# A change to a kernel

A Trainium2 kernel in raw Bass. Each change is traced through the code before it is run; then its result is given, and at the end why.

## The inputs

From the reference program:

~~~python
D_MODEL = 1024
BATCH = 1
SEQ = 256
DEPTH = 1
R_HEADS = 8
R_HEAD_DIM = 64
R_WIDTH = R_HEADS * R_HEAD_DIM
DECAY_LORA = 64
ICLR_LORA = 64
GATE_LORA = 160
LNX_EPS = 64e-5
R_COLS = 3 * R_WIDTH + DECAY_LORA + ICLR_LORA + GATE_LORA
N_Q_HEADS = 8
N_KV_HEADS = 2
GQA = N_Q_HEADS // N_KV_HEADS
HEAD_DIM = 64
N_WIDTH = N_Q_HEADS * HEAD_DIM
KV_WIDTH = N_KV_HEADS * HEAD_DIM
N_COLS = N_WIDTH + 6 * KV_WIDTH + 3 * N_Q_HEADS
CMP_BLOCK = 32
CMP_STRIDE = 16
CMP_HIDDEN = 256
SEL_BLOCK = 64
SEL_TOPK = 16
WINDOW = 512
Q_BLOCK = 128
ROPE_THETA = 500000.0
ROT_DIM = HEAD_DIM // 4
IN_COLS = R_COLS + N_COLS
MIX_WIDTH = R_WIDTH + N_WIDTH
D_FF = ((8 * D_MODEL + 3 * 256 - 1) // (3 * 256)) * 256
NORM_EPS = 1e-6
MASK = -1e30
FORCE = 1e6
DEPTH_2 = 2
CTX_LEN = 256
GRID_W = 64
N_MOD = 9
D_FF_2 = 2816
EPS = 1e-6
NEG_INF = -1e30
NA_HEADS = 4
NA_WIN_H_MAX = 8
NA_WIN_W = 16
NA_QCB = 16
NA_KCB = 32
NA_WIDTH = NA_HEADS * HEAD_DIM
POOL_WINDOWS = (2, 4, 8, 16)
POOL_GROUPS = 4
def setup_inputs(seed=0):
    out = dict(first_inputs(seed))
    for name, value in second_inputs(seed + 1).items():
        if name != "x":
            out[name + "_2"] = value
    return out
def setup_inputs(seed=0):
    import zlib
    import numpy as np
    out = dict(_drawn_inputs(seed))
    spreads = {}
    factors = {'norm_mix': 3.406,
     'w2': 3.703,
     'a0': 3.51,
     'k_k': 3.157,
     'lnx_w': 6.706,
     'lnx_b': 8.0,
     'pe_k': 8.0,
     'bk1': 8.0,
     'pe_v': 2.952,
     'bv1': 8.0,
     'norm_ffn': 3.924,
     'na_rpb_2': 8.0,
     'q_norm_g_2': 8.0,
     'k_norm_g_2': 8.0}
    for name, (base, spread) in spreads.items():
        noise = np.random.default_rng([zlib.crc32(name.encode()), seed]).standard_normal(out[name].shape)
        drawn = base * np.exp(spread * noise) if base else spread * noise
        out[name] = __import__('jax').numpy.asarray(drawn.astype(out[name].dtype))
    for name, factor in factors.items():
        out[name] = (out[name] * factor).astype(out[name].dtype)
    return out
~~~

## The kernel

This version passes the check below. Parts that the changes do not touch are left out, as marked.

~~~python
from contextlib import ExitStack
import math
import numpy as np
import concourse.bass as bass
from concourse import mybir
F32 = mybir.dt.float32
F32R = mybir.dt.float32r
I32 = mybir.dt.int32
ALU = mybir.AluOpType
ACT = mybir.ActivationFunctionType
AX_X = mybir.AxisListType.X
P = 128
D = 1024
KT = D // P
S = 256
T2 = 2 * S
# ... lines 17 to 22 left out
HD = 64
NEG = -1e30
RING = 3
HEAD_K = KT // 2
# ... lines 27 to 29 left out
CH = KT * 2 * P
DECAY = math.exp(-0.5)
SCALE = HD ** -0.5
CHUNK = 64
# ... lines 34 to 39 left out
    at, n = {}, 0
    for name, w in names:
        at[name] = (n, w)
# ... lines 43 to 45 left out
    at, n = const_layout()
# ... lines 47 to 120 left out
    at, n = {}, 0
    for name, w in names:
        at[name] = (n, w)
# ... lines 124 to 126 left out
VAT, VN = vec_layout()
M_G2, M_G2T, M_LORA, M_CK2, M_CV2, M_POOL = 0, 512, 1024, 1536, 1792, 1920
MN = 1920 + 2 * 2 * P
def counts(names):
    return {n: i + 1 for i, n in enumerate(names)}
def one(ap):
    return ap.unsqueeze(1)
def wait(eng, sem, v):
    if not isinstance(v, int) or v > 0:
        eng.wait_ge(sem, v)
def chunk_loop(eng, base, n, body, lead=0, unroll=False):
# ... lines 138 to 146 left out
        rest = 0
# ... lines 148 to 156 stand in the diff
PAIRED = [a for first, n, _ in BATCHES for a in range(first, first + n - 1, 2)]
IN_TILES = (12, 4, 6, 0, 2, 8, 10, 18, 14, 16, 20, 22)
IN_SHIFTED = 7
IN2 = (4, 5, 6, 3, 2, 1, 0)
class Product:
    def __init__(self, base, raw0, name, n, kt, mt, tokens, kind, first=0, tile0=0, ada=0, ada_at=(), inner=(0, 0)):
        self.base, self.name, self.n, self.kt, self.mt = base, name, n, kt, mt
        self.tokens, self.kind, self.first = tokens, kind, first
        self.ahead = None
        self.norm = None
        self.squares = None
        self.tile0 = tile0
        self.ada0, self.ada_at = ada, ada_at
        self.inner = inner
        self.size = kt * mt * P
        self.end = base + n
        self.raw0 = raw0
    def ada(self, k):
        return self.ada0 + self.ada_at.index(k)
    def place(self, k):
        return self.raw0 + k + sum(a <= k for a in self.ada_at) + (self.inner[1] if k >= self.inner[0] else 0)
    def loaded(self, k, r=0, back=0):
        x = self.place(k) - back
        return x // RING + r, x % RING
# ... lines 181 to 183 left out
    def add(name, n, kt, mt, tokens, kind, first=0, tile0=0, ada_at=(), ):
        base = out[-1].end if out else 0
# ... lines 186 to 192 left out
    def add_gu(name, tokens, half, ada_at=()):
# ... lines 194 to 200 left out
    for half in range(2):
# ... lines 202 to 204 left out
        for half in range(2):
# ... lines 206 to 210 left out
        for half in range(2):
# ... lines 212 to 223 left out
        p.norm = n
    for p, n in zip(projs, ["0.1", "1.1"]):
        p.norm = n
# ... lines 227 to 233 left out
    for pr in products:
# ... lines 235 to 243 left out
def program(nc, dram, out):
    ctx = ExitStack()
    cursor = [16512]
    def place(name, shape, dt, off=None):
        n = int(np.prod(shape[1:])) * 4
        if off is None:
            off = cursor[0]
            cursor[0] += (n + 31) // 32 * 32
        return nc.alloc_sbuf_tensor_at(name, shape, dt, offset=off)
    def sem(name):
        return ctx.enter_context(nc.semaphore(name))
    h = place("h", [P, KT, T2], F32)
    at_a = cursor[0]
    a_hi = place("a_hi", [P, KT, T2], F32R)
    a_lo = place("a_lo", [P, KT, T2], F32R)
# ... lines 259 to 261 left out
    raw = [place(f"raw{i}", [P, CH], F32) for i in range(RING)]
    at_w = cursor[0]
    w_hi = [place(f"w_hi{i}", [P, CH], F32R) for i in range(RING)]
    w_lo = [place(f"w_lo{i}", [P, CH], F32R) for i in range(RING)]
    consts = place("consts_sb", [P, CN], F32)
    vecs = place("vecs_sb", [P, VN], F32)
# ... lines 268 to 272 left out
    half_gate = place("half_gate", [P, LAYERS, 2, KT, 2], F32)
# ... lines 274 to 279 stand in the diff
    first_rs = place("first_rs", [P, S], F32)
    first_gain = place("first_gain", [P, KT], F32)
    sd = place("sd", [P, 8], F32)
    head_sd = place("head_sd", [P, 16], F32)
    rn = place("rn", [P, 40], F32)
    unshift = place("unshift", [P, 15], F32)
    at_sq = cursor[0]
    ctx_sq = place("ctx_sq", [P, S], F32)
# ... lines 288 to 293 stand in the diff
    p1 = place("p1", [P, 25, S], F32, at_f)
    direct = [place(f"direct{i}", [P, CH], F32, at_f + 28672 + 4 * CH * i) for i in range(2)]
    p2 = place("p2", [P, 14, T2], F32, at_f)
    psum = ctx.enter_context(nc.psum_tensor("ps", [P, 8, 512], F32))
    ps = [psum[:, i, :] for i in range(8)]
    def con(name, lo=0, hi=None):
        o, w = CAT[name]
        return consts[:, o + lo:o + (w if hi is None else hi)]
# ... lines 302 to 308 stand in the diff
    landed = [sem(f"landed{i}") for i in range(RING)]
    hi_ready = sem("hi_ready")
    lo_ready = sem("lo_ready")
    chunk_mult = sem("chunk_mult")
    chunk_drained = sem("chunk_drained")
# ... lines 314 to 316 left out
    unshift_ready = sem("unshift_ready")
# ... lines 318 to 322 left out
    sq_ready = sem("sq_ready")
    sq_added = sem("sq_added")
    sq_cleared = sem("sq_cleared")
    res_drained = sem("res_drained")
    head_lo = sem("head_lo")
# ... lines 328 to 331 left out
    ms_ready = sem("ms_ready")
    sd_ready = sem("sd_ready")
    inv_ready = sem("inv_ready")
    rs_ready = sem("rs_ready")
    nrm_ready = sem("nrm_ready")
    ahi_ready = sem("ahi_ready")
    a_ready = sem("a_ready")
# ... lines 339 to 341 left out
    silu_c_ready = sem("silu_c_ready")
# ... lines 343 to 356 left out
    products = plan()
# ... lines 358 to 360 left out
    for pr in products:
# ... lines 362 to 366 left out
    def source(pr, i):
        if pr.kind == "proj1":
            return dram[pr.name][IN_TILES[i] // 2]
        if pr.kind == "proj2":
            return dram[pr.name][IN2[i]]
        return dram[pr.name][bass.ds(pr.first + i, 1)].rearrange("a p f -> p (a f)") if not isinstance(i, int) \
            else dram[pr.name][pr.first + i]
# ... lines 374 to 378 left out
    a_norms = [k for k in norms if k != "final2"]
    def split_hi(act, c, at, slot, size):
        turn, b = at
        act.wait_ge(landed[b], 16 * (turn + 1))
        wait(act, chunk_mult, c - RING + 1)
        nc.scalar.activation(w_hi[slot][:, 0:size], raw[b][:, 0:size], ACT.Copy).then_inc(hi_ready, 1)
    def split_lo(dve, c, at, slot, size, cols=None, done=None):
        turn, b = at
        dve.wait_ge(hi_ready, c + 1)
        cols = slice(0, size) if cols is None else cols
        nc.vector.tensor_tensor(w_lo[slot][:, cols], raw[b][:, cols], w_hi[slot][:, cols].bitcast(F32),
                                ALU.subtract).then_inc(lo_ready if done is None else done, 1)
    def multiply(pe, pr, c, slot, banks, lhs, rhs, start=True, stop=True, before=None):
        pe.wait_ge(lo_ready, c + 1)
        wait(pe, chunk_drained, c - RING + 1)
        for m in range(pr.mt):
            for k in range(pr.kt):
                if before is not None:
                    before(m, k)
                w1, w2 = lhs(slot, m, k)
                a1, a2 = rhs(k)
                nc.tensor.matmul(banks[m], w1, a1, start=start and k == 0, stop=False)
                nc.tensor.matmul(banks[m], w1, a2, start=False, stop=False)
                last = nc.tensor.matmul(banks[m], w2, a1, start=False, stop=stop and k == pr.kt - 1)
        last.then_inc(chunk_mult, 1)
    def by_cols(kt, width):
        def lhs(slot, m, k):
            o = k * width + m * P
            return w_hi[slot][:, o:o + P], w_lo[slot][:, o:o + P]
# ... lines 408 to 411 left out
    def bank(slot, m, n):
        return ps[2 * slot + m][:, 0:n]
    def multiply_ada_half(pe, at, b, half):
        turn, slot = at
# ... lines 416 to 427 left out
        turn, slot = at
# ... lines 429 to 437 left out
        turn, slot = pr.loaded(0)
# ... lines 439 to 455 left out
        to = 2 * a
# ... lines 457 to 462 left out
    def early_ada(pe, n=1):
        for _ in range(n):
            a = early[0]
            first, _, bk = next(b for b in reversed(BATCHES) if b[0] <= a)
            x = early_at + a
            at, half = (x // RING, x % RING), (a - first) % 2
            if a - half in PAIRED:
                multiply_ada_half(pe, at, ps[bk][:, 64 * (a - half - first):64 * (a - half - first) + P], half)
            else:
                multiply_ada(pe, at, ps[bk][:, 64 * (a - first):64 * (a - first + 1)])
            early[0] += 1
# ... lines 474 to 484 left out
    def stream_drain(dve, a):
        drain_ada(dve, a, 1, ps[6][:, 0:64], flat(mx[:])[:, 0:64])
    def inner_ada(pe, l, a):
        pr = inners[l]
        multiply_ada_half(pe, pr.loaded(pr.inner[0], 0, pr.inner[1] - a), ps[6 + a // 2 % 2][:, S:S + P], a % 2)
    def inner_drain(dve, l, o):
        pr = inners[l]
# ... lines 492 to 497 left out
    def whole_key(key):
        return key in feeds and whole(feeds[key])
    def tokens_of(pr, i):
        if pr.kind == "proj2" and pr.name != "w_in_0" and IN2[i] not in (1, 2, 6):
            return S
        return pr.tokens
# ... lines 504 to 506 left out
        key, c = pr.norm, pr.base
        lhs = by_part if pr.kind == "gu" else by_cols(pr.kt, pr.mt * P)
# ... lines 509 to 544 left out
    def pe_third_by_halves(pe, pr, lhs):
# ... lines 546 to 548 left out
        for w, cols in halves(pr.norm):
            for k in range(KT):
                pe.wait_ge(a_ready, unit(pr.norm, k, w))
                for m in range(pr.mt):
                    o = ps[2 * (c % RING) + m][:, cols]
                    w1, w2 = lhs(c % RING, m, k)
                    a1, a2 = a_hi[:, k, cols], a_lo[:, k, cols]
                    nc.tensor.matmul(o, w1, a1, start=k == 0, stop=False)
# ... lines 557 to 562 stand in the diff
        if pr.kind == "down":
# ... lines 564 to 570 left out
        first = 0
# ... lines 572 to 574 left out
                pe.wait_ge(shift_split, 2)
# ... lines 576 to 610 stand in the diff
                n = tokens_of(pr, i)
# ... lines 612 to 614 left out
                multiply(pe, pr, c, c % RING, [bank(c % RING, m, n) for m in range(2)], lhs,
                         lambda k: (a_hi[:, k, 0:n], a_lo[:, k, 0:n]),
                         before=lambda m, k: k or pe_second(pe, pr, i, m))
# ... lines 618 to 624 left out
        def body(c, slot, k, r, before=None):
# ... lines 626 to 634 left out
        if pr.kind in ("down", "res"):
# ... lines 636 to 638 left out
    def second_steps(pr, split, evac, hook, early=lambda: None):
# ... lines 640 to 651 left out
        at, q = (pr, i + 2) if i + 2 < pr.n else (pr.ahead, i + 2 - pr.n)
        return pr.base + i + 2, at.loaded(q), (pr.base + i + 2) % RING, at.size
    def staged(eng, pr, split, evac, chained, evac_ada=None, hi=False):
# ... lines 655 to 686 left out
        if pr.ahead is not None:
            if not soon:
                split(c + 1, pr.ahead.loaded(0), (c + 1) % RING, pr.ahead.size)
# ... lines 690 to 695 stand in the diff
            lead=0 if pr.norm is None else RING, unroll=context_ahead(pr, 0))
        for i in (pr.n - 2, pr.n - 1):
            body(pr.base + i, (pr.base + i) % RING, i, two_behind(pr, i))
    def staged_two_ahead(eng, pr, split, evac, hi=False):
# ... lines 700 to 703 left out
        ahead = [] if pr.ahead is None else [0, 1]
# ... lines 705 to 714 left out
    def square_buffer(pr, slot, m):
        i = (slot - pr.base) % RING
        return gu[(pr.mt * i + m) % RING]
# ... lines 718 to 720 left out
    def act_product(act, pr):
        t = pr.tokens
        def split(c, at, slot, size):
            split_hi(act, c, at, slot, size)
        def evac(c, slot, i):
            if pr.squares is not None:
                for m in range(pr.mt):
# ... lines 728 to 737 left out
                    last.then_inc(sq_ready, 1)
# ... lines 739 to 743 left out
# ... lines 744 to 753 stand in the diff
                return
            if pr.kind == "proj2" and i == 0:
                n = tokens_of(pr, 0)
                for m in range(2):
                    act.wait_ge(scaled_ready, 2 * scaled_keys.index(pr.norm) + m + 1)
                    for w in range(n // S):
                        cols = slice(w * S, (w + 1) * S)
# ... lines 761 to 798 left out
        if whole(pr):
            def body(c, slot, i, behind):
# ... lines 801 to 806 stand in the diff
            staged(act, pr, split, evac, chained[pr.base], hi=True)
    def add_square(dve, key, q, b, t):
        dve.wait_ge(sq_ready, KT * norm_serial(key) + q + 1)
        wait(dve, sq_added, added_before(key) + q)
        nc.vector.tensor_tensor(silu_g[:, 0:t], silu_g[:, 0:t], b[:, 0:t], ALU.add).then_inc(sq_added, 1)
    def dve_product(dve, pr, step, gate=None):
        t = pr.tokens
        def split(c, at, slot, size):
            split_lo(dve, c, at, slot, size)
# ... lines 816 to 834 left out
        def evac(c, slot, i):
# ... lines 836 to 857 left out
            if pr.kind == "proj2" and i == 0:
# ... lines 859 to 861 left out
                dve.wait_ge(scaled_ready, 2 * scaled_keys.index(pr.norm) + 2)
                for m in range(2):
                    for w in range(n // S):
                        x = p2[:, 8 + m, w * S:(w + 1) * S]
                        last = nc.vector.tensor_scalar(x, x, lift[:, m, w:w + 1], vcol("q_g", l), ALU.add, ALU.mult)
# ... lines 867 to 884 stand in the diff
# ... lines 885 to 929 left out
        if pr.squares is not None:
            nc.vector.memset(silu_g[:, 0:sq_cols(pr)], 0.0).then_inc(sq_cleared, 1)
            dve.wait_ge(sq_cleared, norm_serial(pr.squares) + 1)
            if pr.kind == "down" and leads(pr.squares) and pr.squares != "0.0":
# ... lines 934 to 939 stand in the diff
            staged(dve, pr, split, evac, chained[pr.base], lambda a: stream_drain(dve, a))
    squared = {pr.squares: pr for pr in products if pr.squares is not None}
    ress = [pr for pr in products if pr.kind == "res"]
    projs = [pr for pr in products if pr.kind == "proj2"]
# ... lines 944 to 950 stand in the diff
        return sum(norms[k][1] // S + (k == "ffn") - (k == "0.0") for k in list(norms)[:norm_serial(key)])
# ... lines 952 to 955 left out
    def rs_bank(w):
        return ps[6 + w][:, w * S:(w + 1) * S]
    def norm_serial(key, a=False):
# ... lines 959 to 965 stand in the diff
            return vcol(name, i)
        if key == "0.0" and w == 0:
            return first_gain[:, k:k + 1]
        l, n = int(key[0]), int(key[2])
        return gmod[:, l, n, k, w:w + 1]
    def halves(key):
        t = norms[key][1]
        if "." not in key:
            return [(0, slice(0, t))]
        return [(w, slice(w * S, (w + 1) * S)) for w in range(t // S)]
# ... lines 976 to 981 left out
    def leads(key):
        return key in lead_keys
# ... lines 984 to 990 left out
        return (lead_res_hi, lead_res_lo) if key in after_res else (a_hi, a_lo)
# ... lines 992 to 994 left out
        if pr.squares in ("0.2", "1.2") and i < 2:
# ... lines 996 to 1005 left out
        first, second = lead_tiles(key)
# ... lines 1007 to 1062 left out
        return max(unit(key, k, w) for w in range(n))
    def nrm_tile(key, k):
        return nrm[:, k % HEAD_K if key in after_res else k]
    def splits_left(key, low=False):
        pr = feeds.get(key)
# ... lines 1068 to 1070 left out
        return [(pr.base + i, pr.loaded(i), (pr.base + i) % RING, pr.size) for i in range(done, 2 if whole(pr) else RING)]
# ... lines 1072 to 1089 stand in the diff
            nc.scalar.activation(a_hi[:, :, S:S + 2], shift_c[:, :, 0:2], ACT.Copy).then_inc(shift_split, 1)
        if key.startswith("final") or whole_key(key):
            return
        for k, parts in unit_order(key):
            if leads(key) and key not in after_res:
                if k < KT - 1:
                    act.wait_ge(lead_used, (KT - 1) * lead_keys.index(key) + k + 1)
                else:
                    act.wait_ge(chunk_mult, feeds[key].base + 1)
            for w, c in parts:
                act.wait_ge(nrm_ready, unit(key, k, w))
                if "." in key:
                    nc.scalar.activation(a_hi[:, k, c], nrm_tile(key, k)[:, c], ACT.Identity,
# ... lines 1103 to 1111 stand in the diff
        if key in alone:
# ... lines 1113 to 1116 left out
            return nc.tensor.matmul(ps[7][:, j:j + 1], sq, mean, start=start, stop=stop, skip_group_check=True)
# ... lines 1118 to 1123 stand in the diff
                last = column(j, silu_g[:, x * P:(x + 1) * P], j == 0, not summed_last(key))
            if key == "ffn":
                pe.wait_ge(ctx_squared, 1)
                for j in range(2):
# ... lines 1128 to 1134 stand in the diff
        def spread_first():
            pe.wait_ge(inv_ready, n + 1)
            if key == "0.0":
                spread(ps[6], 0, slice(S, S + P))
                spread(ps[6], 1, slice(S + P, T2)).then_inc(turned_ready, 1)
        def spread_all():
            if key == "0.0":
                pe.wait_ge(first_rms, 3)
            for w, _ in own_halves(key):
                for j in range(2):
                    last = spread(rs_bank(w), (4 if key == "0.0" else 2 * w) + j, slice(j * P, (j + 1) * P))
                last.then_inc(rs_ready, 1)
            if key == "ffn":
# ... lines 1148 to 1153 stand in the diff
            pe_lead(pe, feeds[key], {at[0]: [sums], at[1]: [spread_first, spread_all]})
        else:
            sums()
            spread_first()
            spread_all()
# ... lines 1159 to 1169 stand in the diff
        inverse = nc.vector.reciprocal(sd[:, 0:columns(key)], sd[:, 0:columns(key)])
        inverse.then_inc(inv_ready, 1)
        if key == "0.0":
            dve.wait_ge(inv_ready, n + 1)
# ... lines 1174 to 1185 left out
        nh = len(own_halves(key))
        def lower(k, parts=None):
            for w, c in parts or own_halves(key):
                dve.wait_ge(ahi_ready, unit(key, k, w))
                if "." in key:
                    nc.vector.scalar_tensor_tensor(a_lo[:, k, c], nrm_tile(key, k)[:, c], shift(key, k, w),
                                                   a_hi[:, k, c].bitcast(F32), ALU.add,
                                                   ALU.subtract).then_inc(a_ready, 1)
# ... lines 1194 to 1215 stand in the diff
        if by_halves(key):
            for part in halves(key):
                w, c = part
                dve.wait_ge(rs_ready, spreads_before(key) + w + 1)
# ... lines 1220 to 1233 left out
        if key in alone:
# ... lines 1235 to 1293 left out
    cos1 = place("cos1", [P, S], F32)
# ... lines 1295 to 1297 left out
    shift_c = place("shift_c", [P, KT, 32], F32, at_pos)
# ... lines 1299 to 1307 left out
    aa = h[:, 4:8, S:T2]
# ... lines 1309 to 1313 left out
    th = temp("th", [P, 3, S], at_f + 25 * K1)
# ... lines 1315 to 1365 left out
    sines_ready = sem("sines_ready")
# ... lines 1367 to 1373 stand in the diff
        step(nc.vector.tensor_scalar(cos1[:], cos1[:], con("freq"), None, ALU.mult))
        step(nc.vector.tensor_scalar(sin1[:], cos1[:], 1.0 / (2 * math.pi), MAGIC, ALU.mult, ALU.add))
        step(nc.vector.tensor_scalar(sin1[:], sin1[:], MAGIC, None, ALU.subtract))
# ... lines 1377 to 1388 stand in the diff
    x_ready = sem("x_ready")
# ... lines 1390 to 1452 left out
    rw_act = sem("rw_act")
    rw_pe = sem("rw_pe")
    RD = counts(["cum", "kinv", "kk", "brk", "tokin"] + ["tok1", "tok3", "bonus", "tok5", "tok7"]
# ... lines 1456 to 1462 stand in the diff
                + ["ysq", "ysd"])
# ... lines 1464 to 1501 left out
    def pe_ahead(pe, k):
# ... lines 1503 to 1522 left out
        elif k == 11:
# ... lines 1524 to 1526 left out
            pe.wait_ge(chunk_drained, 10)
# ... lines 1528 to 1538 stand in the diff
            last.then_inc(rw_act, 1)
        elif k == 4:
            act.wait_ge(rw_pe, RP["zw"])
# ... lines 1542 to 1552 stand in the diff
        elif k == 11:
            act_part(act, 0)
    def dve_ahead(dve, k):
        V = nc.vector
        dve.wait_ge(chunk_drained, k + 1)
# ... lines 1558 to 1734 left out
        A = nc.scalar.activation
# ... lines 1736 to 1772 left out
    def pe_rwkv(pe):
# ... lines 1774 to 1794 left out
# ... lines 1795 to 1802 stand in the diff
                if e >= 3:
                    pe.wait_ge(rw_dve if (e - 3) % 2 else rw_act, (RD if (e - 3) % 2 else RA)[f"tok{e - 3}"])
# ... lines 1805 to 1811 left out
        half = [slice(0, HD), slice(HD, P)]
# ... lines 1813 to 1997 left out
                j.col, j.tile, j.tok = i * P, 4 + m, mixed_at("first")
# ... lines 1999 to 2039 left out
        slot = (score_slot(key) + j % 2) % RING
# ... lines 2041 to 2199 left out
        first = EARLY_JOBS
# ... lines 2201 to 2453 left out
        for at, v, b in ((4, 2, 7), (5, 0, 7), (6, 1, 6)):
# ... lines 2455 to 2576 left out
        at = 2 if l == 0 else 1
# ... lines 2578 to 2584 left out
    flow += [("norm", "final2")]
# ... lines 2586 to 2593 stand in the diff
                sp.dma_start(raw[b][:], dram["w_ada"][a]).then_inc(landed[b], 16)
# ... lines 2595 to 2602 left out
        for pr in products:
            def free(k, r, back, pr=pr):
                x = pr.place(k) - back - RING
                if x >= 0:
                    for s, v in freed_by[x]:
# ... lines 2608 to 2613 stand in the diff
                        b = pr.loaded(k, r, pr.inner[1] - a)[1]
                        load_ada(sp, b, pr.ada0 + a, a % 2 if pr.inner[1] > 1 else None)
                if k in pr.ada_at:
                    free(k, r, 1)
                    b = pr.loaded(k, r, 1)[1]
                    sp.dma_start(raw[b][:], dram["w_ada"][pr.ada(k)]).then_inc(landed[b], 16)
# ... lines 2620 to 2629 stand in the diff
# ... lines 2630 to 2652 left out
    def _(pool):
        pool.wait_ge(ctx_loaded, 16)
        square_ctx(pool)
        for l in range(LAYERS):
            pool.wait_ge(chunk_drained, projs[l].base + 4)
# ... lines 2658 to 2667 stand in the diff
# ... lines 2668 to 2670 left out
            elif kind == "attend":
# ... lines 2672 to 2689 stand in the diff
# ... lines 2690 to 2696 left out
    def _(dve):
        made = [0]
        def step(ins):
            made[0] += 1
            ins.then_inc(dve_step, 1)
            dve.wait_ge(dve_step, made[0])
        for i, v in enumerate((1e-6, 64e-5, 1e-6 * 2.0 ** -20)):
# ... lines 2704 to 2721 stand in the diff
# ... lines 2722 to 2816 left out
    dram = {k[3:]: nc.dram_tensor(k, v.shape, mybir.dt.from_np(v.dtype), kind="ExternalInput").ap()
            for k, v in arrays.items()}
# ... lines 2819 to 2823 left out
~~~

## The check

Each version is built for the chip and then run in the instruction-level simulator with its race detector on. The run must end, and the outputs must be finite and agree with the reference within bounds. A version can fail by a data race, a semaphore race, a deadlock, NaN or inf, wrong values, a read of memory that it has not written, or a refusal by the build. The simulator fills memory that was never written with NaN and refuses most reads of bytes that still belong to an earlier tile. The race detector takes semaphore waits and drains, with what follows from them, as order. Queue order serves between TensorE's matmuls and transposes, except in the row-tile case below; on another engine it does not order a compute instruction's write after an earlier compute instruction's read, whatever the distance. It also counts as data races, when nothing orders them, two engines on one PSUM bank and 32-partition quadrant, reads included; two matmuls from different row tiles of one tiling mode into one bank and quadrant; and two Pool instructions in which different Q7 cores both read or both write the same 16 partitions, the cores being counted from each operand's start partition. A wait on an engine's compute instruction covers its earlier compute instructions. Most reads of SBUF or PSUM bytes last written under another tensor's name are refused, padding included.

## Change 1, to the kernel above

~~~diff
--- before.py
+++ after.py
@@ -148,9 +148,9 @@
     for k in range(lead + rest * RING, n):
         body(base + k, (base + k) % RING, k, 0)
 ADA = N_MOD * KT // 2
-BATCHES = [(4, 5, 3), (9, 8, 3), (17, 3, 7)]
+BATCHES = [(3, 6, 3), (9, 8, 3), (17, 3, 7)]
 EARLY = 20
-AHEAD_AT = (3, 8, 9, 10)
+AHEAD_AT = (3, 8, 10)
 AHEAD = len(AHEAD_AT)
 INNER = {"w_out": (1, 8), "w_out_0": (2, 24), "w_out_1": (2, 10), "w_gu": (2, 1), "w_gu1_0": (2, 1), "w_in_0": (2, 1),
          "w_gu2_0": (2, 1), "w_gu1_1": (2, 1), "w_in_1": (2, 1)}
@@ -274,6 +274,7 @@
     silu_c = place("silu_c", [P, KT, 32], F32)
     eps = place("eps", [P, 4], F32)
     warm = place("warm", [P, 1], F32)
+    warm_silu = place("warm_silu", [P, 1], F32)
     at_rt = cursor[0]
     rt = place("rt", [P, T2], F32)
     at_rs = cursor[0]
@@ -288,6 +289,8 @@
     at_silu = cursor[0]
     silu_g = place("silu_g", [P, T2], F32)
     gu = [place(f"gu{i}", [P, T2], F32) for i in range(RING)]
+    in_rs = place("in_rs", [P, S], F32, at_a + 4 * (KT * T2 - S))
+    in_tmp = [place(f"in_tmp{m}", [P, S], F32, at_a + 4 * (KT * T2 + m * T2 + S)) for m in range(2)]
     nrm = place("nrm", [P, KT, T2], F32, at_f)
     lead_res_hi = place("lead_res_hi", [P, KT, T2], F32R, at_f + 8192)
     lead_res_lo = place("lead_res_lo", [P, KT, T2], F32R, at_f + 24576)
@@ -302,7 +305,13 @@
     def vcol(name, i=0, n=1, rows=slice(0, P)):
         o = VAT[name][0] + i
         return vecs[rows, o:o + n]
-    x_loaded = sem("x_loaded")
+    x_loaded = [sem(f"x_loaded{i}") for i in range(2)]
+    vecs_loaded = sem("vecs_loaded")
+    head_landed = sem("head_landed")
+    head_hi = sem("head_hi")
+    in_hi = sem("in_hi")
+    in_lo = sem("in_lo")
+    in_scaled = sem("in_scaled")
     consts_loaded = sem("consts_loaded")
     tables_loaded = sem("tables_loaded")
     mats_loaded = sem("mats_loaded")
@@ -557,6 +566,39 @@
                     nc.tensor.matmul(o, w1, a2, start=False, stop=False)
                     last = nc.tensor.matmul(o, w2, a1, start=False, stop=k == KT - 1)
         last.then_inc(chunk_mult, 1)
+    def pe_first_chunks(pe, pr, lhs, rhs):
+        sums, spread_first, spread_all = pe_norm(pe, "mix")
+        def second(m, k):
+            if (m, k) == (0, HEAD_K):
+                pe.wait_ge(lo_ready, 2)
+            if (m, k) == (1, 2):
+                sums()
+        def third(m, k):
+            if (m, k) == (0, 2):
+                spread_first()
+                spread_all()
+        def products_of(c, m, k):
+            w1, w2 = lhs(c, m, k)
+            a1, a2 = rhs(k)
+            nc.tensor.matmul(bank(c, m, S), w1, a1, start=k == 0, stop=False)
+            nc.tensor.matmul(bank(c, m, S), w1, a2, start=False, stop=False)
+            return nc.tensor.matmul(bank(c, m, S), w2, a1, start=False, stop=k == KT - 1)
+        for k in range(KT):
+            pe.wait_ge(in_lo, k + 1)
+            if k == 0:
+                pe.wait_ge(head_lo, 1)
+            if k == HEAD_K:
+                pe.wait_ge(lo_ready, 1)
+            for m in range(2):
+                last = products_of(0, m, k)
+        last.then_inc(chunk_mult, 1)
+        pe.wait_ge(head_lo, 2)
+        for m in range(2):
+            for k in range(KT):
+                second(m, k)
+                last = products_of(1, m, k)
+        last.then_inc(chunk_mult, 1)
+        multiply(pe, pr, 2, 2, [bank(2, m, S) for m in range(2)], lhs, rhs, before=third)
     def pe_product(pe, pr):
         t = pr.tokens
         lhs = by_part if pr.kind == "gu" else by_cols(pr.kt, pr.mt * P)
@@ -576,35 +618,9 @@
         elif leads(pr.norm):
             pe_second_chunk(pe, pr, lhs)
             first = 2
-        elif pr.norm is not None:
+        elif pr.norm == "mix":
+            pe_first_chunks(pe, pr, lhs, rhs)
             first = RING
-            if pr.norm == "mix":
-                pe.wait_ge(head_lo, 2)
-            else:
-                pe.wait_ge(lo_ready, pr.base + 2)
-            wait(pe, chunk_drained, pr.base)
-            serial = units_before(pr.norm)
-            nh = len(halves(pr.norm))
-            for i, ks in [(i, [k]) for k in range(HEAD_K) for i in (0, 1)] + [(2, range(HEAD_K))] \
-                    + [(i, range(HEAD_K, KT)) for i in range(RING)]:
-                if i == 2 and ks[0] == 0:
-                    pe.wait_ge(lo_ready, pr.base + RING)
-                slot = (pr.base + i) % RING
-                n = tokens_of(pr, i)
-                for m in range(pr.mt):
-                    for k in ks:
-                        a1, a2 = a_hi[:, k, 0:n], a_lo[:, k, 0:n]
-                        w1, w2 = lhs(slot, m, k)
-                        o = bank(slot, m, n)
-                        if i == 0 and m == 0:
-                            pe.wait_ge(ahi_ready, serial + nh * (k + 1))
-                        nc.tensor.matmul(o, w1, a1, start=k == 0, stop=False)
-                        nc.tensor.matmul(o, w2, a1, start=False, stop=False)
-                        if i == 0 and m == 0:
-                            pe.wait_ge(a_ready, serial + nh * (k + 1))
-                        last = nc.tensor.matmul(o, w1, a2, start=False, stop=k == KT - 1)
-                if ks[-1] == KT - 1:
-                    last.then_inc(chunk_mult, 1)
         if pr.kind == "proj2":
             for i in range(first, pr.n):
                 c = pr.base + i
@@ -690,6 +706,28 @@
             if pr.ahead.norm and not soon:
                 split(c + 2, pr.ahead.loaded(1), (c + 2) % RING, pr.ahead.size)
         evac(c, c % RING, pr.n - 1)
+    def in_split(pr, split, q):
+        at, i = (pr, q) if q < pr.n else (pr.ahead, q - pr.n)
+        split(pr.base + q, at.loaded(i), (pr.base + q) % RING, at.size)
+    def act_in(pr, split, evac):
+        for i in range(pr.n):
+            if i < RING:
+                in_split(pr, split, i + RING)
+            elif i > RING and i + 2 <= pr.n:
+                in_split(pr, split, i + 2)
+            evac(pr.base + i, (pr.base + i) % RING, i)
+    def dve_in(pr, split, evac, evac_ada, between):
+        for i in range(pr.n):
+            if i in pr.ada_at and i > RING:
+                evac_ada(pr.ada(i))
+            if i > RING + 1 and i + 2 <= pr.n:
+                in_split(pr, split, i + 2)
+            evac(pr.base + i, (pr.base + i) % RING, i)
+            if i <= RING:
+                in_split(pr, split, i + RING)
+            if i == 1:
+                evac_ada(pr.ada(RING))
+            between(i)
     def staged_whole(eng, pr, body):
         chunk_loop(eng, pr.base, pr.n - 2, lambda c, slot, k, r: body(
             c, slot, k + RING * r, (c + 2, pr.loaded(k + 2, r), (slot + 2) % RING, pr.size)),
@@ -744,10 +782,10 @@
             if pr.kind in ("proj1", "tail1"):
                 at = i if pr.kind == "proj1" else IN_SHIFTED
                 if at < IN_SHIFTED or pr.kind == "tail1":
-                    act.wait_ge(chunk_mult, c + 1)
                     for m in range(pr.mt):
                         j = IN_TILES[i] + m if pr.kind == "proj1" else 24
-                        nc.scalar.activation(p1[:, j, :], ps[2 * slot + m][:, 0:S], ACT.Identity,
+                        act.wait_ge(in_scaled, 2 * at + m + 1)
+                        nc.scalar.activation(p1[:, j, :], in_tmp[m][:], ACT.Identity,
                                              scale=unshift[:, min(j, 14):min(j, 14) + 1]).then_inc(unshifted, 1)
                 if pr.kind == "proj1":
                     act_ahead(act, i, c)
@@ -801,6 +839,8 @@
                 split(*behind)
                 evac(c, slot, i)
             staged_whole(act, pr, body)
+        elif pr.kind == "proj1":
+            act_in(pr, split, evac)
         elif two_ahead(pr):
             staged_two_ahead(act, pr, split, evac, hi=True)
         else:
@@ -867,18 +907,23 @@
                 last.then_inc(chunk_drained, 1)
                 return
             dve.wait_ge(chunk_mult, c + 1)
+            shifted = pr.kind == "tail1" or pr.kind == "proj1" and i < IN_SHIFTED
+            if shifted:
+                for m in range(pr.mt):
+                    nc.vector.tensor_tensor(in_tmp[m][:], ps[2 * slot + m][:, 0:S], in_rs[:],
+                                            ALU.mult).then_inc(in_scaled, 1)
             for m in range(pr.mt):
                 j = pr.mt * i + m
                 b = ps[2 * slot + m]
                 if pr.kind in ("proj1", "tail1"):
                     tile = IN_TILES[i] + m if pr.kind == "proj1" else 24
-                    if pr.kind == "tail1" or i < IN_SHIFTED:
+                    if shifted:
                         dve.wait_ge(unshifted, (2 * i if pr.kind == "proj1" else 2 * IN_SHIFTED) + m + 1)
-                        last = nc.vector.scalar_tensor_tensor(p1[:, tile, 1:S], b[:, 0:S - 1],
+                        last = nc.vector.scalar_tensor_tensor(p1[:, tile, 1:S], in_tmp[m][:, 0:S - 1],
                                                               vcol("mu", min(tile, 14)), p1[:, tile, 1:S],
                                                               ALU.mult, ALU.add)
                     else:
-                        last = nc.vector.tensor_copy(p1[:, tile, :], b[:, 0:S])
+                        last = nc.vector.tensor_tensor(p1[:, tile, :], b[:, 0:S], in_rs[:], ALU.mult)
                 elif pr.kind == "proj2":
                     n = tokens_of(pr, i)
                     j = 2 * IN2[i] + m
@@ -934,6 +979,8 @@
                 copy_shift(dve, pr.squares)
         if whole(pr):
             staged_whole(dve, pr, evac_whole)
+        elif pr.kind == "proj1":
+            dve_in(pr, split, evac, lambda a: stream_drain(dve, a), lambda i: dve_tables(dve, step, i))
         elif two_ahead(pr):
             staged_two_ahead(dve, pr, split, evac)
         else:
@@ -944,7 +991,7 @@
     def sq_cols(pr):
         return T2 if pr.squares == "0.0" else pr.tokens
     def summed_last(key):
-        return 1 if key == "mix" else 0 if leads(key) else squared[key].mt
+        return 0 if key == "mix" or leads(key) else squared[key].mt
     def added_before(key):
         return sum(KT - summed_last(k) for k in list(norms)[:norm_serial(key)])
     def spreads_before(key):
@@ -959,7 +1006,7 @@
         keys = a_norms if a else list(norms)
         return keys.index(key)
     def units_before(key):
-        return sum(KT * len(halves(k)) for k in a_norms[:a_norms.index(key)] if not whole_key(k))
+        return sum(KT * len(halves(k)) for k in a_norms[:a_norms.index(key)] if k != "mix" and not whole_key(k))
     def gain(key, k, w):
         if "." not in key:
             name, i = {"mix": ("norm_mix", k), "ffn": ("norm_ffn", k), "final2": ("final_g", k)}[key]
@@ -1072,18 +1119,12 @@
     def act_norm(act, key):
         n = norm_serial(key)
         left = splits_left(key)
-        if key == "mix":
-            for k in range(KT):
-                wait(act, sq_added, k - RING + 1)
-                nc.scalar.activation(gu[k % RING][:, 0:S], h[:, k, 0:S], ACT.Square).then_inc(sq_ready, 1)
-            c, at, slot, size = left[0]
-            split_hi(act, c, at, slot, size)
         act.wait_ge(ms_ready, n + 1)
         nc.scalar.activation(sd[:, 0:columns(key)], ps[7][:, 0:columns(key)], ACT.Sqrt, bias=eps[:, 0:1]).then_inc(sd_ready, 1)
         if key == "0.0":
             act.wait_ge(first_rms, 1)
             nc.scalar.activation(sd[:, 4:6], sd[:, 6:8], ACT.Sqrt, bias=eps[:, 0:1]).then_inc(first_rms, 1)
-        for c, at, slot, size in left[1:-1] if key == "mix" else left:
+        for c, at, slot, size in left:
             split_hi(act, c, at, slot, size)
         if key == "1.2":
             act.wait_ge(chunk_mult, feeds[key].base)
@@ -1103,9 +1144,52 @@
                                          bias=shift(key, k, w)).then_inc(ahi_ready, 1)
                 else:
                     nc.scalar.activation(a_hi[:, k, c], nrm_tile(key, k)[:, c], ACT.Copy).then_inc(ahi_ready, 1)
-            if key == "mix" and k == HEAD_K - 1:
-                c, at, slot, size = left[-1]
-                split_hi(act, c, at, slot, size)
+    def act_half(act, c, half):
+        cols = slice(CH // 2 * half, CH // 2 * (half + 1))
+        act.wait_ge(landed[c] if half else head_landed, 16 if half else 16 * (c + 1))
+        nc.scalar.activation(w_hi[c][:, cols], raw[c][:, cols], ACT.Copy).then_inc(hi_ready if half else head_hi, 1)
+    def act_root(act):
+        pr = products[0]
+        for half in range(2):
+            act_half(act, 0, half)
+            act.wait_ge(x_loaded[half], 16)
+            for k in range(HEAD_K * half, HEAD_K * (half + 1)):
+                nc.scalar.activation(a_hi[:, k, 0:S], h[:, k, 0:S], ACT.Copy,
+                                     scale=gain("mix", k, 0)).then_inc(in_hi, 1)
+        for half in range(2):
+            act_half(act, 1, half)
+        for k in range(KT):
+            wait(act, sq_added, k - RING + 1)
+            nc.scalar.activation(gu[k % RING][:, 0:S], h[:, k, 0:S], ACT.Square).then_inc(sq_ready, 1)
+        split_hi(act, 2, pr.loaded(2), 2, pr.size)
+        act.wait_ge(ms_ready, 1)
+        nc.scalar.activation(sd[:, 0:2], ps[7][:, 0:2], ACT.Sqrt, bias=eps[:, 0:1]).then_inc(sd_ready, 1)
+    def dve_half(dve, c, half):
+        cols = slice(CH // 2 * half, CH // 2 * (half + 1))
+        dve.wait_ge(hi_ready if half else head_hi, c + 1)
+        nc.vector.tensor_tensor(w_lo[c][:, cols], raw[c][:, cols], w_hi[c][:, cols].bitcast(F32),
+                                ALU.subtract).then_inc(lo_ready if half else head_lo, 1)
+    def dve_root(dve, step):
+        pr = products[0]
+        nc.vector.memset(silu_g[:, 0:S], 0.0).then_inc(sq_cleared, 1)
+        nc.vector.tensor_scalar(unshift[:], vcol("mu", 0, 15), -1.0, 1.0, ALU.mult, ALU.add).then_inc(unshift_ready, 1)
+        for half in range(2):
+            dve_half(dve, 0, half)
+            for k in range(HEAD_K * half, HEAD_K * (half + 1)):
+                dve.wait_ge(in_hi, k + 1)
+                nc.vector.scalar_tensor_tensor(a_lo[:, k, 0:S], h[:, k, 0:S], gain("mix", k, 0),
+                                               a_hi[:, k, 0:S].bitcast(F32), ALU.mult,
+                                               ALU.subtract).then_inc(in_lo, 1)
+        for half in range(2):
+            dve_half(dve, 1, half)
+        dve.wait_ge(sq_cleared, 1)
+        for k in range(KT):
+            add_square(dve, "mix", k, gu[k % RING], S)
+        split_lo(dve, 2, pr.loaded(2), 2, pr.size)
+        dve.wait_ge(sd_ready, 1)
+        nc.vector.reciprocal(sd[:, 0:2], sd[:, 0:2]).then_inc(inv_ready, 1)
+        dve.wait_ge(rs_ready, 1)
+        step(nc.vector.tensor_copy(in_rs[:], rs_bank(0)))
     def pe_norm(pe, key):
         n, t = norm_serial(key), norms[key][1]
         mean = con("ones")[:, 0:1]
@@ -1118,6 +1202,8 @@
         def spread(b, j, cols):
             return nc.tensor.transpose(b[:, cols], sd[:, j:j + 1].to_broadcast([P, P]), con("ident"))
         def sums():
+            if key == "mix":
+                pe.wait_ge(consts_loaded, 16)
             tiles = [(0, 0), (1, 1), (4, 2), (5, 3)] if key == "0.0" else [(j, j) for j in range(t // P)]
             pe.wait_ge(sq_added, added_before(key) + KT - summed_last(key))
             for j, x in tiles:
@@ -1128,7 +1214,7 @@
                     last = column(2 + j, ctx_sq[:, j * P:(j + 1) * P], False, True)
             for m in range(summed_last(key)):
                 pe.wait_ge(sq_ready, KT * (n + 1) - summed_last(key) + m + 1)
-                b = gu[(KT - 1) % RING] if key == "mix" else square_buffer(squared[key], (squared[key].end - 1) % RING, m)
+                b = square_buffer(squared[key], (squared[key].end - 1) % RING, m)
                 for j, x in tiles:
                     last = column(j, b[:, x * P:(x + 1) * P], False, m == summed_last(key) - 1)
             last.then_inc(ms_ready, 1)
@@ -1148,6 +1234,8 @@
                 for j in range(2):
                     last = spread(rs_bank(1), 2 + j, slice(j * P, (j + 1) * P))
                 last.then_inc(rs_ready, 1)
+        if key == "mix":
+            return sums, spread_first, spread_all
         if leads(key):
             at = (FIRST_SUMS_AT, FIRST_SPREAD_AT) if key == "0.0" else \
                 (WHOLE_SUMS_AT, WHOLE_SPREAD_AT) if whole_key(key) else (SUMS_AT, SPREAD_AT)
@@ -1159,11 +1247,6 @@
     def dve_norm(dve, key, step):
         n, t = norm_serial(key), norms[key][1]
         left = splits_left(key, True)
-        if key == "mix":
-            nc.vector.memset(silu_g[:, 0:t], 0.0).then_inc(sq_cleared, 1)
-            dve.wait_ge(sq_cleared, 1)
-            for k in range(KT - 1):
-                add_square(dve, key, k, gu[k % RING], t)
         if whole_key(key):
             split_lo(dve, *left[0])
         dve.wait_ge(sd_ready, n + 1)
@@ -1194,22 +1277,16 @@
                 else:
                     nc.vector.tensor_tensor(a_lo[:, k, c], nrm_tile(key, k)[:, c], a_hi[:, k, c].bitcast(F32),
                                             ALU.subtract).then_inc(a_ready, 1)
-        if key == "mix":
-            split_lo(dve, *left[0], slice(0, CH // 2), head_lo)
         for k in range(0 if by_halves(key) or whole_key(key) else KT):
             for w, c in own_halves(key):
                 if k == 0:
                     dve.wait_ge(rs_ready, spreads_before(key) + w + 1)
                 nc.vector.scalar_tensor_tensor(nrm_tile(key, k)[:, c], h[:, k, c], gain(key, k, w), rs_bank(w),
                                                ALU.mult, ALU.mult).then_inc(nrm_ready, 1)
-            if key == "mix" and k == 0:
-                split_lo(dve, *left[1], slice(0, CH // 2), head_lo)
-            if nh == 2 or k == 0 and key != "mix":
+            if nh == 2 or k == 0:
                 lower(k)
-            elif k > 1 or key == "mix" and k:
+            elif k > 1:
                 lower(k - 1)
-            if key == "mix" and k in (1, 2):
-                split_lo(dve, *left[k - 1], slice(CH // 2, CH), lo_ready)
             if k == HEAD_K:
                 for c, at, slot, size in left[-1:]:
                     split_lo(dve, c, at, slot, size)
@@ -1367,7 +1444,14 @@
     TWO_PI_HI, TWO_PI_MID = 6.28125, 2029.0 / 2 ** 20
     TWO_PI_LO = 2 * math.pi - TWO_PI_HI - TWO_PI_MID
     MAGIC = 1.5 * 2 ** 23
-    def dve_tables(dve, step):
+    def dve_tables(dve, step, i):
+        if i == 7:
+            dve.wait_ge(sines_ready, 2)
+            step(nc.vector.tensor_tensor(cos1[:], rt[:, 0:S], rt[:, 0:S], ALU.mult))
+            step(nc.vector.tensor_scalar(cos1[:], cos1[:], -2.0, 1.0, ALU.mult, ALU.add))
+            nc.vector.memset(shift_c[:], 0.0)
+        if i != 6:
+            return
         dve.wait_ge(pos_loaded, 16)
         dve.wait_ge(tables_loaded, 16)
         step(nc.vector.tensor_copy(cos1[:], pos_i[:]))
@@ -1377,12 +1461,7 @@
         for part in (TWO_PI_HI, TWO_PI_MID, TWO_PI_LO):
             step(nc.vector.scalar_tensor_tensor(cos1[:], sin1[:], -part, cos1[:], ALU.mult, ALU.add))
         nc.vector.tensor_scalar(cos1[:], cos1[:], 3.1415925, -3.1415925, ALU.min, ALU.max).then_inc(angle_ready, 1)
-        dve.wait_ge(sines_ready, 2)
-        step(nc.vector.tensor_tensor(cos1[:], rt[:, 0:S], rt[:, 0:S], ALU.mult))
-        step(nc.vector.tensor_scalar(cos1[:], cos1[:], -2.0, 1.0, ALU.mult, ALU.add))
     def act_tables(act):
-        nc.scalar.activation(silu_c[:, :, 0:2], vcol("c", 0, 16).rearrange("p (k w) -> p k w", w=2),
-                             ACT.Silu).then_inc(silu_c_ready, 1)
         act.wait_ge(angle_ready, 1)
         nc.scalar.activation(sin1[:], cos1[:], ACT.Sin).then_inc(sines_ready, 1)
         nc.scalar.activation(rt[:, 0:S], cos1[:], ACT.Sin, scale=0.5).then_inc(sines_ready, 1)
@@ -1456,7 +1535,7 @@
                 + ["a16t.0", "a16.0", "a16t.1", "gram1.0", "a16.1", "gram1.1"]
                 + [f"{n}.{i}" for n in ("gram2", "t0", "t1", "t2", "td", "nt", "x1", "tinv", "qv") for i in range(2)]
                 + ["u.0", "s.0", "u.1", "s.1", "u.2", "s.2", "y.0", "u.3", "y.1", "yc", "yinv", "yscaled", "yout"])
-    RA = counts(["lat", "krsq", "sigw", "aa", "kksqrt", "glat", "exps", "gcopy"] + [f"tok{e}" for e in (0, 2, 4, 6)]
+    RA = counts(["lat", "sigw", "krsq", "aa", "kksqrt", "glat", "exps", "gcopy"] + [f"tok{e}" for e in (0, 2, 4, 6)]
                 + [f"{n}.{i}" for i in range(2) for n in ("pw2", "pw2t")] + [f"w1.{i}" for i in range(2)]
                 + [f"{n}.{i}" for i in range(2) for n in ("pw4", "pw4t")]
                 + [f"{n}.{i}" for n in ("pw8t", "tdt", "n", "n2t", "p") for i in range(2)]
@@ -1528,11 +1607,11 @@
             pe_cmp(pe, 0)
     def act_ahead(act, k, c):
         A = nc.scalar.activation
-        if k == 1:
+        if k == 0:
             act.wait_ge(chunk_drained, 1)
-            A(th[0:HD, 0, :], p1[0:HD, 12, :], ACT.Tanh)
-            A(th[:, 1, :], p1[:, 13, :], ACT.Sigmoid).then_inc(rw_act, 1)
-        elif k == 3:
+            A(th[:, 1, :], p1[:, 13, :], ACT.Sigmoid)
+            A(th[0:HD, 0, :], p1[0:HD, 12, :], ACT.Tanh).then_inc(rw_act, 1)
+        elif k == 5:
             act.wait_ge(chunk_drained, 3)
             for m in range(4):
                 last = A(rin[:, m, :], k_t[:, m, :], ACT.Square, scale=vcol("k_k", m))
@@ -1542,11 +1621,12 @@
             for m in range(4):
                 last = A(sig[:, m, :], half_tiles(6, m), ACT.Sigmoid, bias=vcol("w0", m))
             last.then_inc(rw_act, 1)
-        elif k == 6:
             act.wait_ge(rw_pe, RP["za"])
             for m in range(4):
                 last = A(aa[:, m, :], half_tiles(6, m), ACT.Sigmoid, bias=vcol("a0", m))
             last.then_inc(rw_act, 1)
+        elif k == 6:
+            act_tables(act)
         elif k == 8:
             act.wait_ge(rw_pe, RP["kkss"])
             A(head_sd[:], ps[7][:, 0:16], ACT.Sqrt).then_inc(rw_act, 1)
@@ -1795,8 +1875,9 @@
         e = 0
         for src in (v_t, ar[:, :, 0, :], kk[:], aa):
             for i in range(2):
+                if e in (2, 4):
+                    early_ada(pe)
                 if e == 4:
-                    early_ada(pe)
                     pe_cmp_out(pe)
                 if e == 1:
                     pe.wait_ge(rw_act, RA["gcopy"])
@@ -2586,8 +2667,14 @@
     block = ctx.enter_context(nc.Block())
     @block.sync
     def _(sp):
-        sp.dma_start(h[:, :, 0:S], dram["x"][:, :, 0:S]).then_inc(x_loaded, 16)
-        sp.dma_start(vecs[:], dram["vecs"]).then_inc(consts_loaded, 16)
+        first, n = products[0], CH // 2
+        sp.dma_start(vecs[:], dram["vecs"]).then_inc(vecs_loaded, 16)
+        sp.dma_start(raw[0][:, 0:n], source(first, 0)[:, 0:n]).then_inc(head_landed, 16)
+        sp.dma_start(h[:, 0:HEAD_K, 0:S], dram["x"][:, 0:HEAD_K, 0:S]).then_inc(x_loaded[0], 16)
+        sp.dma_start(raw[0][:, n:CH], source(first, 0)[:, n:CH]).then_inc(landed[0], 16)
+        sp.dma_start(h[:, HEAD_K:KT, 0:S], dram["x"][:, HEAD_K:KT, 0:S]).then_inc(x_loaded[1], 16)
+        sp.dma_start(raw[1][:, 0:n], source(first, 1)[:, 0:n]).then_inc(head_landed, 16)
+        sp.dma_start(raw[1][:, n:CH], source(first, 1)[:, n:CH]).then_inc(landed[1], 16)
         sp.dma_start(consts[:, 0:2 * P], dram["consts"][:, 0:2 * P]).then_inc(consts_loaded, 16)
         def load_ada(sp, b, a, half):
             if half is None:
@@ -2608,6 +2695,8 @@
                         sp.wait_ge(s, v + RING * r)
             def load(c, slot, k, r, pr=pr):
                 i = k + RING * r
+                if pr.kind == "proj1" and k < 2:
+                    return
                 if k == pr.inner[0]:
                     for a in range(pr.inner[1]):
                         free(k, r, pr.inner[1] - a)
@@ -2620,10 +2709,10 @@
                 free(k, r, 0)
                 b = pr.loaded(k, r)[1]
                 sp.dma_start(raw[b][:, 0:pr.size], source(pr, i)).then_inc(landed[b], 16)
-                if isinstance(c, int) and c == RING - 1:
+                if pr.kind == "proj1" and k == RING + 1:
                     sp.dma_start(pos_i[:], dram["positions"].to_broadcast([P, S])).then_inc(pos_loaded, 16)
                     sp.dma_start(consts[:, 2 * P:], dram["consts"][:, 2 * P:]).then_inc(tables_loaded, 16)
-                if pr.kind == "proj1" and k == RING:
+                if pr.kind == "proj1" and k == RING + 1:
                     sp.dma_start(mats[:], dram["mats"]).then_inc(mats_loaded, 16)
                 if pr.kind == "proj2" and k == RING:
                     sp.wait_ge(chunk_mult, pr.base)
@@ -2658,10 +2747,10 @@
             pool_mix(pool, l)
     @block.tensor
     def _(pe):
-        pe.wait_ge(consts_loaded, 32)
         for kind, x in flow:
             if kind == "norm":
-                pe_norm(pe, x)
+                if x != "mix":
+                    pe_norm(pe, x)
             elif kind == "product":
                 pe_product(pe, x)
             elif kind == "rwkv":
@@ -2672,18 +2761,21 @@
                 pe_attend(pe, x)
     @block.scalar
     def _(act):
-        act.wait_ge(consts_loaded, 32)
         act.wait_ge(silu_c_cleared, 1)
+        nc.scalar.activation(warm_silu[:], eps[:, 0:1], ACT.Silu)
+        act.wait_ge(vecs_loaded, 16)
+        nc.scalar.activation(silu_c[:, :, 0:2], vcol("c", 0, 16).rearrange("p (k w) -> p k w", w=2),
+                             ACT.Silu).then_inc(silu_c_ready, 1)
         nc.scalar.activation(warm[:], eps[:, 0:1], ACT.Sqrt)
-        act.wait_ge(x_loaded, 16)
         drained = 0
         for kind, x in flow:
             if kind == "norm":
                 if drained:
                     act.wait_ge(chunk_drained, drained)
-                act_norm(act, x)
                 if x == "mix":
-                    act_tables(act)
+                    act_root(act)
+                else:
+                    act_norm(act, x)
             elif kind == "product":
                 act_product(act, x)
                 drained = x.end
@@ -2704,18 +2796,15 @@
             last = nc.vector.memset(eps[:, i:i + 1], v)
         step(last)
         nc.vector.memset(silu_c[:], 0.0).then_inc(silu_c_cleared, 1)
-        dve.wait_ge(consts_loaded, 32)
-        dve.wait_ge(x_loaded, 16)
+        dve.wait_ge(vecs_loaded, 16)
         for kind, x in flow:
             if kind == "norm":
                 if x == "0.0":
                     dve.wait_ge(ctx_loaded, 16)
-                dve_norm(dve, x, step)
                 if x == "mix":
-                    nc.vector.tensor_scalar(unshift[:], vcol("mu", 0, 15), -1.0, 1.0, ALU.mult,
-                                            ALU.add).then_inc(unshift_ready, 1)
-                    dve_tables(dve, step)
-                    nc.vector.memset(shift_c[:], 0.0)
+                    dve_root(dve, step)
+                else:
+                    dve_norm(dve, x, step)
             elif kind == "product":
                 gate = None
                 if x.name.startswith("w_dn1"):
~~~

### Trace

1. The hunks, in order.
- BATCHES becomes (3,6,3),(9,8,3),(17,3,7); AHEAD_AT drops 9.
- `warm_silu` is new. `in_rs` and `in_tmp[0..1]` overlay `a_hi`/`a_lo` columns S..T2.
- `x_loaded` becomes two semaphores; `vecs_loaded`, `head_landed`, `head_hi`, `in_hi`, `in_lo`, `in_scaled` are new.
- `pe_first_chunks` replaces the mix branch; `act_in`, `dve_in`, `in_split` replace the staging of proj1.
- The proj1/tail1 evacuation scales by `in_rs`, for the shifted tiles into `in_tmp`.
- `summed_last("mix")` becomes 0; `units_before` skips mix.
- `act_root`, `dve_root`, `act_half`, `dve_half` replace the mix norm.
- Tables move to i=6 and 7; RA order and `act_ahead` positions change; an `early_ada` is added at e=2.
- The sync queue splits its first loads; the PE, ACT and DVE preambles lose the `consts_loaded` wait of 32.

2. Batches. AHEAD is 3, so streamed tiles are 0..2 and early tiles 3..19, 17 in all; 6+8+3=17. Pairs start at 3, 5, 7, 9, 11, 13, 15, 17, and 19 is single. The largest first-batch column is 64·6=384, inside bank 3. The extra call at e=2 matches the extra tile. The drains of these batches are left out.

3. Overlays. `in_rs` starts at at_a + 4·(8·512−256), which is `a_hi` k=7, columns 256..511. `in_tmp[m]` starts at 4·(4096+512m+256), which is `a_lo` k=m, columns 256..511. The mix path writes only `a_hi[:, k, 0:S]` and `a_lo[:, k, 0:S]`, so the bytes are disjoint. Columns of `a_hi` beyond S belong to later stages, which come after proj1.

4. Producers of the first product. ACT writes `a_hi[:, k, 0:S]` after `x_loaded[half]` and increments `in_hi`. DVE waits `in_hi >= k+1` and writes `a_lo`, incrementing `in_lo`; PE waits `in_lo >= k+1`. At k=0 PE waits `head_lo` 1, at k=4 `lo_ready` 1. For chunk 1 it waits `head_lo` 2, then `lo_ready` 2 at (0,4). Chunk 2 waits `lo_ready` 3. `by_cols` addresses k*width, so the first half of a chunk is k=0..3, agreeing with the CH//2 split. No wait is missing on this side.

5. Does the root deadlock? Squares follow both split chunks on ACT; DVE adds eight and `sq_added` reaches 8. PE reaches `sums` at chunk 1, (1,2), waiting 8 with `summed_last` 0. `split_lo` of chunk 2 stands before DVE's `sd_ready` wait, so PE can enter chunk 2 and run `spread_first` at (0,2). ACT takes the root after `ms_ready` 1, DVE inverts, PE spreads, DVE copies `in_rs`. The chain ends.

6. The loads behind those splits. The sync queue issues, with no wait among them:
`sp.dma_start(raw[0][:, 0:n], ...).then_inc(head_landed, 16)`, then the first half of x on `x_loaded[0]`, then raw[0]'s second half on `landed[0]`, x's second half on `x_loaded[1]`, then
`sp.dma_start(raw[1][:, 0:n], ...).then_inc(head_landed, 16)`.
The reader is `act.wait_ge(landed[c] if half else head_landed, 16 if half else 16 * (c + 1))`. For c=0, half=0 it waits `head_landed >= 16`; for c=1 it waits 32.

7. Can the wait for 16 be met by increments of the raw[1] load? Both transfers may be in flight, since nothing holds the fourth DMA after the first until the first has landed. The Trainium skill's DMA page ("DMA: Bandwidth & Descriptors") says a DMA's increment of 16 is made of separate increments by engines that finish independently, and that two DMAs in flight on one semaphore can pass an intermediate count before the earlier one has fully landed; it asks for one semaphore per in-flight slot. It also says completion is not FIFO per issuing engine.

With real numbers: 10 increments from raw[0]'s head and 6 from raw[1]'s head give 16, and ACT's Copy then reads partitions of `raw[0][:, 0:1024]` that have not arrived. The wait of 32 is sound, because it is the total. The wait of 16 is not.

8. Does some other wait order them? ACT's earlier waits are `silu_c_cleared` and `vecs_loaded`; neither reaches these loads. The sync queue waits for nothing before its fifth raw or x load. `x_loaded` was split in two and `landed[]` is per slot, but `head_landed` is one name. The semaphore race stays open, on the first weight split of the kernel.

9. Evacuation. DVE writes `in_tmp[m]` and increments `in_scaled`; ACT waits `2*at+m+1`, scales into p1 and increments `unshifted`; DVE waits `unshifted` before reading `in_tmp`, which also orders its own write before its read. For i=0 these counts are 1 and 2, for i=6 13 and 14, for the tail (at=7) 15.

The next chunk's write of `in_tmp` follows DVE's own read. `dve_ahead` begins with `dve.wait_ge(chunk_drained, k + 1)`, which would order them if called each trip; the calling line is left out. Each multiply has one PSUM input and one SBUF input, within the PSUM rule.

10. Staging trips. ACT splits 3, 4, 5 at i=0..2, nothing at i=3, then 6 at i=4 and 7 at i=5. DVE splits 3..6 at i=0..3, then 7 at i=5. DVE's split of 6 waits `hi_ready` 7, which ACT issues at i=4 after evacuating 3; DVE has evacuated 3 before it waits. No cycle appears.

11. RA order. `act_ahead` now runs lat at k=0, sigw and then aa at k=4 (the `elif k == 6` between them is removed), krsq at k=5. RA lists `"lat", "sigw", "krsq", "aa"`, so RA["krsq"] is 3 while its increment is the fourth; aa is the third. A reader of `rin` waiting RA["krsq"]=3 is released by aa. That would be a data race unless a later wait covers it: `hi_ready` 9, issued by ACT at i=6, follows krsq, and it reaches a PE reader placed after chunk 8's `lo_ready` wait. The position of the kkss matmul is left out, so this second fault is possible, not proved.

12. Preambles. `sums` waits `consts_loaded` 16 before the first use of ones and ident. ACT and DVE read `vecs` after `vecs_loaded` 16. `warm_silu` reads `eps`, covered by `silu_c_cleared`, which DVE increments after the memsets. These hold.

13. Weighing. The shared `head_landed` is met first, at ACT's first split, and its ambiguity exists whatever the schedule. The RA disagreement comes later, and its reader is unseen. The forecast is a semaphore race at the wait `head_landed >= 16`; the main alternative is a data race on `rin` through RA, should the race checker treat the two loads on one queue as ordered.

Verdict before the run: it fails with a semaphore race (chance of passing: 14 in 100).

### Result

The version failed with a semaphore race.

~~~text
SemaphoreRace: Activation (I-12204) waits for semaphore $103 head_landed >= 16, which can be met by SP (I-187) (incremented it to 16) and also by SP (I-191) (incremented it to 32): on hardware the wait may pass after either.
~~~

## Trying a fix

Steps 6 to 8 already found this fault: I-187 is the head load of `raw[0]`, I-191 that of `raw[1]`, and `head_landed >= 16` is the c=0, half=0 wait of `act_half`. Each load needs its own semaphore. Step 11's RA slip is mended too: `aa` is incremented third, `krsq` fourth.

~~~diff
--- before.py
+++ after.py
@@ -308,5 +308,5 @@
     x_loaded = [sem(f"x_loaded{i}") for i in range(2)]
     vecs_loaded = sem("vecs_loaded")
-    head_landed = sem("head_landed")
+    head_landed = [sem(f"head_landed{i}") for i in range(2)]
     head_hi = sem("head_hi")
     in_hi = sem("in_hi")
@@ -1147,5 +1147,5 @@
     def act_half(act, c, half):
         cols = slice(CH // 2 * half, CH // 2 * (half + 1))
-        act.wait_ge(landed[c] if half else head_landed, 16 if half else 16 * (c + 1))
+        act.wait_ge(landed[c] if half else head_landed[c], 16)
         nc.scalar.activation(w_hi[c][:, cols], raw[c][:, cols], ACT.Copy).then_inc(hi_ready if half else head_hi, 1)
     def act_root(act):
@@ -1536,5 +1536,5 @@
                 + [f"{n}.{i}" for n in ("gram2", "t0", "t1", "t2", "td", "nt", "x1", "tinv", "qv") for i in range(2)]
                 + ["u.0", "s.0", "u.1", "s.1", "u.2", "s.2", "y.0", "u.3", "y.1", "yc", "yinv", "yscaled", "yout"])
-    RA = counts(["lat", "sigw", "krsq", "aa", "kksqrt", "glat", "exps", "gcopy"] + [f"tok{e}" for e in (0, 2, 4, 6)]
+    RA = counts(["lat", "sigw", "aa", "krsq", "kksqrt", "glat", "exps", "gcopy"] + [f"tok{e}" for e in (0, 2, 4, 6)]
                 + [f"{n}.{i}" for i in range(2) for n in ("pw2", "pw2t")] + [f"w1.{i}" for i in range(2)]
                 + [f"{n}.{i}" for i in range(2) for n in ("pw4", "pw4t")]
@@ -2670,9 +2670,9 @@
         first, n = products[0], CH // 2
         sp.dma_start(vecs[:], dram["vecs"]).then_inc(vecs_loaded, 16)
-        sp.dma_start(raw[0][:, 0:n], source(first, 0)[:, 0:n]).then_inc(head_landed, 16)
+        sp.dma_start(raw[0][:, 0:n], source(first, 0)[:, 0:n]).then_inc(head_landed[0], 16)
         sp.dma_start(h[:, 0:HEAD_K, 0:S], dram["x"][:, 0:HEAD_K, 0:S]).then_inc(x_loaded[0], 16)
         sp.dma_start(raw[0][:, n:CH], source(first, 0)[:, n:CH]).then_inc(landed[0], 16)
         sp.dma_start(h[:, HEAD_K:KT, 0:S], dram["x"][:, HEAD_K:KT, 0:S]).then_inc(x_loaded[1], 16)
-        sp.dma_start(raw[1][:, 0:n], source(first, 1)[:, 0:n]).then_inc(head_landed, 16)
+        sp.dma_start(raw[1][:, 0:n], source(first, 1)[:, 0:n]).then_inc(head_landed[1], 16)
         sp.dma_start(raw[1][:, n:CH], source(first, 1)[:, n:CH]).then_inc(landed[1], 16)
         sp.dma_start(consts[:, 0:2 * P], dram["consts"][:, 0:2 * P]).then_inc(consts_loaded, 16)
~~~

Each half-chunk wait now names a semaphore that only one load raises before it, so 16 means that load has landed. One more semaphore is used. The RA swap makes a `krsq` wait need the fourth increment; a PE wait for it placed before chunk 5 would deadlock, which is unlikely given the moved code. A hidden fault in left-out readers or in the reuse of `in_tmp` is the main remaining risk. Chance of passing: 77 in 100.

The patched version failed with a data race.

~~~text
RaceCondition: Single-core race (core 0)
READ(h_49) without proper synchronization with prior op WRITE(h_49) which is Activation instruction #53, but this READ is only synchronized with Activation instructions through #50.
Prior Instruction I-12292 : ACT Activation wait:S[chunk_drained]>=3 out=[dt.float32@h_49_set+256:[[4096, 128], [1, 256]]] in=[dt.float32@p1_91_set+1024:[[6400, 128], [1, 256]], 0, dt.float32@vecs_sb_64_set+103:[[327, 128], [1, 1]], 0] func=ActivationFunctionType.Square 
Current Instruction I-1554 :  PE Matmult wait:S[rw_act]>=3 out=[dt.float32@ps_set+3584:[[4096, 128], [1, 2]]] in=[dt.float32@consts_sb_63_set+256:[[2959, 128], [64, 2]], dt.float32@h_49_set+256:[[4096, 128], [1, 128]]] start_tensor_calc=True stop_tensor_calc=True tile_size=(128, 128) tile_position=(0, 0) 
~~~

### A second try, on top of the first

The first fault is gone: the message is about `rin`, not `head_landed`. The extra edit to RA brought this one. I-12292 is the Square of `act_ahead` at k=5 over `p1` tile 4, waiting `chunk_drained` 3, so it is krsq. The PE matmul I-1554, into bank 7 (3584 = 7·512), waits `rw_act >= 3`. With the patched list krsq is 4 and aa is 3, so the left-out wait likely names aa, whose Sigmoid read that bank, and lets its count cover krsq. ACT increments lat, sigw, aa, krsq. In the change's own list aa is 4, so a wait for aa covers all four increments, whatever the order of the last two. Step 11's concern does not apply to this reader. The repair restores that list; the two head semaphores stay.

~~~diff
--- before.py
+++ after.py
@@ -1536,5 +1536,5 @@
                 + [f"{n}.{i}" for n in ("gram2", "t0", "t1", "t2", "td", "nt", "x1", "tinv", "qv") for i in range(2)]
                 + ["u.0", "s.0", "u.1", "s.1", "u.2", "s.2", "y.0", "u.3", "y.1", "yc", "yinv", "yscaled", "yout"])
-    RA = counts(["lat", "sigw", "aa", "krsq", "kksqrt", "glat", "exps", "gcopy"] + [f"tok{e}" for e in (0, 2, 4, 6)]
+    RA = counts(["lat", "sigw", "krsq", "aa", "kksqrt", "glat", "exps", "gcopy"] + [f"tok{e}" for e in (0, 2, 4, 6)]
                 + [f"{n}.{i}" for i in range(2) for n in ("pw2", "pw2t")] + [f"w1.{i}" for i in range(2)]
                 + [f"{n}.{i}" for i in range(2) for n in ("pw4", "pw4t")]
~~~

The matmul's wait becomes `rw_act >= 4`, which only the increment after the four Squares can meet, so both the read of `rin` and the reuse of bank 7 are ordered. Other waits for aa only get stricter. A left-out wait for krsq at 3 would still be met by aa, and a wait for 4 placed before chunk 5 would deadlock; both look unlikely, and the later stages stay as the change wrote them. Chance of passing: 86 in 100.

The patched version passed the check.

The run confirms both head semaphores with RA as the change wrote it; the patched version was not run on a chip. The patch cures the fault and gives up nothing of the change. The first try's words "RA slip is mended" are false for I-1554: that edit let it go before krsq. That its wait names `aa`, and that the Sigmoid read bank 7, were guesses at left-out lines, as was the reading that no `krsq` wait stands at 3.

## Why change 1 failed

The deciding rule is that a wait for at least a count proves a load has landed only when no unordered increment from another load that it does not count can help to fill that count. It comes from the Trainium skill's DMA page, which asks for one semaphore per in-flight slot. In its printed lines, the kernel before the change loaded each slot `raw[b]` on a semaphore of its own, `landed[b]`.

The second fault came from the first try's edit of RA. A wait by count on a semaphore that only one engine's compute instructions increment covers those increments up to that count, so a name may rest on work behind its neighbour's name. With `aa` at 3, the count stopped one short of the Squares; at 4 it covers them.

A chip could be harmed by the shared semaphore: ACT's Copy could split weights that have not arrived. Not run there.

The trace in hindsight. Steps 6 and 7 decided it, and both hold: one semaphore for two unordered loads, tested against a wait of 16. Step 8 then looked for another order and found none.

Step 11's recount holds: ACT increments in the order lat, sigw, aa, krsq, while `RA` puts krsq third and aa fourth. The fault that it called possible did not show: the patched version keeps this order of `RA` and passes. The first try's run shows a PE reader of `rin` whose wait became too small once `aa` was moved to 3, so that reader likely waits for `aa` and is covered at 4. Whether any reader waits for `krsq` by name is not printed. The overlays, staging trips and preambles of steps 3, 10 and 12 also stand unchanged in the patched version. Steps 2, 9 and 11 rested in part on left-out lines, and each said so.

To carry over. When a change splits loads into pieces, list for each new DMA semaphore every load that increments it; for a wait for less than the total, each increment that it does not count must be ordered after that wait or after the increments that it does count; otherwise the later load needs a semaphore of its own. Before renumbering a list of counts, find every wait that uses its names, since one may cover more work than its name says.
